# A change to a kernel

A Trainium2 kernel in Tile. Each change is traced through the code before it is run; then its result is given, and at the end why.

## The inputs

From the reference program:

~~~python
D_MODEL = 1024
BATCH = 1
SEQ = 1024
DEPTH = 1
DEC_BATCH = 1
DEC_SEQ = 512
PAST_LEN = 128
GRID_W = 64
N_MEM = 256
EPS = 1e-6
POOL_GROUPS = 4
POOL_GROUP_DIM = D_MODEL // 8
POOL_WIDTH = POOL_GROUPS * POOL_GROUP_DIM
POOL_WINDOWS = (2, 4, 8, 16)
N_HEADS = 8
N_KV_HEADS = 2
HEAD_DIM = 64
ATTN_WIDTH = N_HEADS * HEAD_DIM
KV_WIDTH = N_KV_HEADS * HEAD_DIM
AXIS_DIM = HEAD_DIM // 2
ROPE_THETA = 10000.0
Q_BLOCK = 128
N_X_HEADS = 4
X_HEAD_DIM = D_MODEL // 8
X_WIDTH = N_X_HEADS * X_HEAD_DIM
N_BRANCH = 3
BRANCH_WIDTH = 512
IN_WIDTHS = (POOL_WIDTH, POOL_WIDTH, ATTN_WIDTH, KV_WIDTH, KV_WIDTH, ATTN_WIDTH, X_WIDTH, X_WIDTH, N_BRANCH * D_MODEL)
IN_DIM = 2 * POOL_WIDTH + 2 * ATTN_WIDTH + 2 * KV_WIDTH + 2 * X_WIDTH + N_BRANCH * D_MODEL
kernel_name = "hybrid_pool_gqa_xattn_gated_encoder"
_drawn_inputs = setup_inputs
def setup_inputs(seed: int = 0) -> dict:
    key = jax.random.key(seed)
    ks = jax.random.split(key, 20)
    f32 = jnp.float32
    nrm = lambda k, shape, s: (jax.random.normal(k, shape, f32) * s).astype(f32)
    return {
        "x_prompt": nrm(ks[0], (BATCH, SEQ, D_MODEL), 1.0),
        "x_sample": nrm(ks[1], (DEC_BATCH, DEC_SEQ, D_MODEL), 1.0),
        "mem_prompt": nrm(ks[2], (BATCH, N_MEM, D_MODEL), 1.0),
        "mem_sample": nrm(ks[3], (DEC_BATCH, N_MEM, D_MODEL), 1.0),
        "ln_pre": 1.0 + nrm(ks[4], (D_MODEL,), 0.02),
        "ln_post": 1.0 + nrm(ks[5], (D_MODEL,), 0.02),
        "ln_mem": 1.0 + nrm(ks[6], (D_MODEL,), 0.02),
        "w_in": nrm(ks[7], (D_MODEL, IN_DIM), D_MODEL ** -0.5),
        "b_merge": nrm(ks[8], (N_BRANCH, D_MODEL), 0.01),
        "q_norm": 1.0 + nrm(ks[9], (HEAD_DIM,), 0.02),
        "k_norm": 1.0 + nrm(ks[10], (HEAD_DIM,), 0.02),
        "w_pool": nrm(ks[11], (POOL_GROUPS, POOL_GROUP_DIM, POOL_GROUP_DIM), POOL_GROUP_DIM ** -0.5),
        "pool_scale": 1.0 + nrm(ks[12], (POOL_WIDTH,), 0.1),
        "w_mem_kv": nrm(ks[13], (D_MODEL, 2 * X_WIDTH), D_MODEL ** -0.5),
        "w_branch": nrm(ks[14], (N_BRANCH, BRANCH_WIDTH, D_MODEL), BRANCH_WIDTH ** -0.5),
        "w_out": nrm(ks[15], (D_MODEL, D_MODEL), D_MODEL ** -0.5),
    }
def setup_inputs(seed=0):
    import zlib
    import numpy as np
    out = dict(_drawn_inputs(seed))
    spreads = {}
    factors = {'ln_pre': 2.683,
     'ln_post': 10.634,
     'ln_mem': 8.0,
     'b_merge': 23.477,
     'q_norm': 8.0,
     'k_norm': 8.0}
    for name, (base, spread) in spreads.items():
        noise = np.random.default_rng([zlib.crc32(name.encode()), seed]).standard_normal(out[name].shape)
        drawn = base * np.exp(spread * noise) if base else spread * noise
        out[name] = __import__('jax').numpy.asarray(drawn.astype(out[name].dtype))
    for name, factor in factors.items():
        out[name] = (out[name] * factor).astype(out[name].dtype)
    return out
~~~

## The kernel

This version passes the check below. Parts that the changes do not touch are left out, as marked.

~~~python
from contextlib import ExitStack
from functools import partial
from itertools import islice
import numpy as np
import concourse.bass as bass
import concourse.tile as tile
from concourse import mybir
from concourse._compat import with_exitstack
from concourse.masks import make_identity
F32 = mybir.dt.float32
F32R = mybir.dt.float32r
AF = mybir.ActivationFunctionType
ALU = mybir.AluOpType
AX = mybir.AxisListType
P = 128
D = 1024
KC = D // P
BLK = 512
TT = BLK // P
NH, NG, HD = 8, 2, 64
NXH, XHD, NMEM = 4, 128, 256
WINDOWS = (2, 4, 8, 16)
EPS = 1e-6
PAD = 8
OFF = dict(pool_in=0, pool_gate=512, q=1024, k=1536, v=1664, attn_gate=1792, xq=2304, x_gate=2816, merge=3328)
TILES = {}
def _name(key):
    TILES[key] = len(TILES)
for _f in ("pool_in", "pool_gate", "attn_gate", "xq", "x_gate", "q"):
# ... lines 30 to 50 left out
def encoder_kernel(ctx: ExitStack, tc, wt, xs, xts, mt, cols, rows, rope, edge, ys):
    nc = tc.nc
    v, act, pool, pe = nc.vector, nc.scalar, nc.gpsimd, nc.tensor
    const = ctx.enter_context(tc.tile_pool(name="const", bufs=1))
    sb = ctx.enter_context(tc.tile_pool(name="sb", bufs=1))
    st = ctx.enter_context(tc.tile_pool(name="st", bufs=8))
    ps = ctx.enter_context(tc.tile_pool(name="ps", bufs=1, space=bass.MemoryType.PSUM))
    dr = ctx.enter_context(tc.tile_pool(name="dr", bufs=1, space=bass.MemoryType.DRAM))
    count = [0]
    cost = [0.0]
    def nm(s):
        count[0] += 1
        return f"{s}_{count[0]}"
    def U(dt=F32, n=D):
        return sb.tile([P, D + 2 * PAD], dt, tag="u", bufs=NU, name=nm("u"))[:, :n]
    def M(dt=F32R):
        return sb.tile([P, 2048], dt, tag="med", bufs=NM, name=nm("med"))
    def HU(dt=F32):
        return sb.tile([P, BLK], dt, tag="hu", bufs=NHU, name=nm("hu"))
    def RAW():
        return sb.tile([P, D], F32, tag="raw", bufs=NRAW, name=nm("raw"))
    def A(dt=F32):
        return ps.tile([P, 1024], dt, tag="A", bufs=3, name=nm("A"))
    def B(dt=F32):
        return ps.tile([P, 512], dt, tag="B", bufs=2, name=nm("B"))
    def S(n):
        return st.tile([P, n], F32, tag=f"s{n}", bufs=3 if n == 16 else 8, name=nm("s"))
    def scratch(name, shape):
        return dr.tile(shape, F32, tag=name, bufs=1, name=name)
    def run(g):
        for _ in g:
            pass
    def weave(main, fill):
        owed = 0.0
        for more in main:
            owed += more
            while owed > 0:
                c = cost[0]
                if next(fill, fill) is fill:
                    owed = -1e30
                    break
                owed -= cost[0] - c
    def chain(*gs):
        for g in gs:
            yield from g
    def mm(out, l, r, **k):
        cost[0] += out.free_size() / 2.4
        pe.matmul(out, l, r, **k)
    def tr(out, x, i):
        cost[0] += 107 if i is ident else 56
        pe.transpose(out, x, i[:])
    def mm3(out, l, r, first, last, **k):
        mm(out, l[0], r[0], start=first, stop=False, **k)
        mm(out, l[0], r[1], start=False, stop=False, **k)
        mm(out, l[1], r[0], start=False, stop=last, **k)
    def load(out, src):
        return nc.sync.dma_start(out, src)
    colt = const.tile([P, 44], F32, name="colt")
    hbias = const.tile([P, 24], F32, name="hbias")
    ident = const.tile([P, P], F32, name="ident")
    make_identity(nc, ident)
    identr = const.tile([P, P], F32R, name="identr")
    v.tensor_copy(identr[:], ident[:])
    ones = const.tile([P, P], F32, name="ones")
    v.memset(ones[:], 1.0)
    mhalf = const.tile([P, 16], F32, name="mhalf")
    v.memset(mhalf[:], -0.5)
    ropet = const.tile([P, 2, 8, HD // 2], F32, name="ropet")
    gains = const.tile([P, 2, HD], F32, name="gains")
    edget = const.tile([P, 64], F32, name="edget")
    def late_constants():
        load(ropet[:].rearrange("p s t d -> p (s t d)"), rope)
        load(gains[:].rearrange("p i d -> p (i d)"), rows[0:1, D:D + 128].partition_broadcast(P))
        v.tensor_scalar_mul(gains[:, 0], gains[:, 0], HD ** -0.5)
        load(edget[:], edge)
    def lo_of(out, x, hi):
        v.tensor_tensor(out, x, hi.bitcast(F32), op=ALU.subtract)
    def split(hi, lo, x):
        act.activation(hi, x, AF.Copy)
        lo_of(lo, x, hi)
    def WT():
        return [sb.tile([P, D], F32R, tag=t, bufs=NW, name=nm(t)) for t in ("whi", "wlo")]
    def SUM():
        return sb.tile([P, D], F32, tag="sum", bufs=2, name=nm("sum"))
    def weights(*key, pieces=1):
        raw = RAW()
        load(raw[:], wt[TILES[key]])
        hi, lo = WT()
        with tc.high_priority(AHEAD):
            for i in range(pieces):
                s = slice(i * D // pieces, (i + 1) * D // pieces)
                split(hi[:, s], lo[:, s], raw[:, s])
        return lambda s: (hi[:, s], lo[:, s])
    def rstd_of(ss):
        pool.tensor_scalar(ss, ss, EPS, 1.0, op0=ALU.add, op1=ALU.mult)
        n = ss.free_size()
        for i in range(0, n, 4):
            j = slice(i, min(i + 4, n))
            pool.tensor_tensor(ss[:, j], ss[:, j], mhalf[:, :j.stop - i], op=ALU.pow)
    def mean_squares(sq, out):
        b = B()
        for t in range(TT):
            for i, x in enumerate(sq):
                mm(b[:, 2 * t:2 * t + 2], x[:, t * P:(t + 1) * P], ones[:, :2], start=i == 0, stop=i == len(sq) - 1)
        act.activation(out, b[:, :2 * TT].rearrange("p (t s) -> p t s", s=2)[:, :, 0], AF.Copy)
    def squares(x):
        sq, a = M(F32), HU()
        act.activation(sq[:], x, AF.Square, scale=D ** -0.5)
        v.tensor_tensor(sq[:, :D], sq[:, :D], sq[:, D:], op=ALU.add)
        v.tensor_tensor(a[:], sq[:, :BLK], sq[:, BLK:D], op=ALU.add)
        return a
    def spread(r, out=None):
        dg = U()[:, :BLK]
        shape = [P, TT, P]
        v.tensor_tensor(dg.rearrange("p (t m) -> p t m", t=TT), ident[:].unsqueeze(1).broadcast_to(shape),
                        r.unsqueeze(2).broadcast_to(shape), op=ALU.mult)
        b = B()
        cost[0] += 3 * BLK / 2.4
        mm(b[:], ones[:], dg, start=True, stop=True)
        if out is None:
            return b[:]
        with tc.high_priority(EVAC):
            act.activation(out, b[:], AF.Copy)
    def parts_of(h, c, x):
        t = M()
        tv = t[:].rearrange("p (c s n) -> p c s n", c=2, s=2)
        split(tv[:, :, 0], tv[:, :, 1], x.rearrange("p (c n) -> p c n", c=2))
        for i in range(2):
            h[c + i] = tv[:, i, 0], tv[:, i, 1]
    def long_h(xt, h):
        h += [[None] * 4 for _ in range(7)]
        xv = xt.rearrange("p (k t) -> p k t", k=KC)
        q = [[M(F32) for _ in range(2)] for _ in range(2)]
        for j in range(2):
            for i in range(2):
                load(q[i][j][:].rearrange("p (c n) -> p c n", c=4), xv[:, i * 4:i * 4 + 4, j * BLK:(j + 1) * BLK])
        yield
        r, sp, sq = S(16), [], []
        for j in range(2):
            sq.append([squares(q[i][j][:]) for i in range(2)])
            yield
        for j in range(2):
# ... lines 193 to 195 left out
            yield
            sp.append(HU())
            spread(rj, sp[j][:])
            yield
        b11, b12, b21, b22 = [[q[i][j][:, :D], q[i][j][:, D:]] for i in range(2) for j in range(2)]
        def scaled(i, j):
            for c in range(4):
                x = q[i][j][:, c * BLK:(c + 1) * BLK]
                v.scalar_tensor_tensor(x, x, colt[:, i * 4 + c:i * 4 + c + 1], sp[j][:], op0=ALU.mult, op1=ALU.mult)
        def put(k, x):
            for c in range(2):
                parts_of(h[k], 2 * c, x[c])
        def difference(out, a, b):
            for c in range(2):
                v.tensor_tensor(out[c], a[c], b[c], op=ALU.subtract)
        scaled(0, 0)
        put(0, b11)
        yield
        scaled(1, 0)
        put(1, b21)
        yield
        scaled(0, 1)
        scaled(1, 1)
        yield
        t3, t4 = (U(), U()), (U(), U())
        difference(t3, b22, b12)
        for c in range(2):
            v.tensor_tensor(b11[c], t3[c], b11[c], op=ALU.add)
        put(2, b11)
        difference(b12, b22, b11)
        put(3, b12)
        put(4, t3)
        put(5, b22)
        difference(t4, b21, b11)
        put(6, t4)
    def short_h(xt, h):
        x = [U() for _ in range(4)]
        r, sp = S(16), HU()
        for c in range(4):
            load(x[c], xt[:, c * D:(c + 1) * D])
        yield
        sums = []
        for c in range(2):
            a = RAW()
            act.activation(a[:], x[2 * c], AF.Square, scale=D ** -0.5)
            b = RAW()
            act.activation(b[:], x[2 * c + 1], AF.Square, scale=D ** -0.5)
            v.tensor_tensor(a[:], a[:], b[:], op=ALU.add)
            v.tensor_tensor(a[:, :BLK], a[:, :BLK], a[:, BLK:], op=ALU.add)
            sums.append(a)
        yield
        mean_squares(sums, r[:, :TT])
        rstd_of(r[:, :TT])
        yield
        spread(r[:, :TT], sp[:])
        yield
        for k in range(KC):
            xk = x[k // 2][:, k % 2 * BLK:(k % 2 + 1) * BLK]
            v.scalar_tensor_tensor(xk, xk, colt[:, k:k + 1], sp[:], op0=ALU.mult, op1=ALU.mult)
        h += [None] * KC
        yield
        for c in range(4):
            parts_of(h, 2 * c, x[c])
    def products(pairs, h, n, background, twins=0):
        ops, raw, sums = {}, {}, {}
        steps = [(p, j) for j in range(4) for p in range(twins)] + \
                [(p, j) for p in range(twins, len(pairs)) for j in range(4)]
        def additions(p):
            r0, r1 = raw[p]
            a11, a12, a21, a22 = r0[:, :BLK], r0[:, BLK:], r1[:, :BLK], r1[:, BLK:]
            ta, tb = (SUM(), SUM()) if p != 1 or not twins else (U()[:], U()[:])
            s2, s1, s3, s4 = ta[:, :BLK], ta[:, BLK:], tb[:, :BLK], tb[:, BLK:]
            with tc.high_priority(AHEAD):
                v.tensor_tensor(s1, a21, a22, op=ALU.add)
                v.tensor_tensor(s2, s1, a11, op=ALU.subtract)
                v.tensor_tensor(s3, a11, a21, op=ALU.subtract)
                v.tensor_tensor(s4, a12, s2, op=ALU.subtract)
            sums[p] = ta, tb
        def prepare():
            for p, j in steps:
                if j == 0:
                    raw[p] = RAW(), RAW() if p != 1 or not twins else U()
                    for r, key in zip(raw[p], pairs[p]):
                        load(r[:], wt[TILES[key]])
                if j == (1 if p < twins else 0):
                    additions(p)
                x = (raw[p][0][:], *[t[:] for t in sums[p]], raw[p][1][:, BLK:])[j] if j else raw[p][0][:]
                hi, lo = [w[:, :x.free_size()] for w in WT()]
                with tc.high_priority(AHEAD):
                    split(hi, lo, x)
                for k in range(2 if j < 3 else 1):
                    ops[p, 2 * j + k] = [w[:, k * BLK:(k + 1) * BLK] for w in (hi, lo)]
                yield
        prep = prepare()
        done = 0
        def ready(i):
            nonlocal done
            while done < i and next(prep, prep) is not prep:
                done += 1
        banks = [{} for _ in pairs]
        kept = {}
        def keep(k, b):
            kept[k] = HU()
            with tc.high_priority(EVAC):
                act.activation(kept[k][:, :n], b, AF.Copy)
        for at, (p, j) in enumerate(steps):
            take = pairs[p][2]
            def both(i, j, b, k):
                take(i, j, b, kept.pop((p, k))[:, :n])
            ready(at + LOOK)
            for i in (2 * j, 2 * j + 1)[:2 if j < 3 else 1]:
                bank = "XYXZXZX"[i]
                start = bank not in banks[p]
                if start:
                    banks[p][bank] = (A() if bank == "X" else B())[:, :n]
                b = banks[p][bank]
                w = ops.pop((p, i))
                for c in range(4):
                    s = slice(c * P, (c + 1) * P)
                    mm3(b, (w[0][:, s], w[1][:, s]), h[i][c], start and c == 0, c == 3,
                        skip_group_check=True)
                    if c == 1:
                        yield
# ... lines 319 to 328 left out
                elif i == 5:
                    both(0, 1, b, "p16")
                else:
                    take(1, 0, b, None)
                next(background, None)
                yield
    def plain(pairs, h, background, bank):
        for k0, k1, take in pairs:
            for i, key in enumerate((k0, k1)):
                w, b = weights(*key), bank(i)
                for k in range(KC):
                    mm3(b[:], w(slice(k * P, (k + 1) * P)), h[k], k == 0, k == KC - 1)
                    if k == 3:
                        next(background, None)
                        yield
                take(i, 0, b[:], None)
                next(background, None)
                yield
    def single(i):
        return B()
    def either(i):
        return (A() if i % 2 else B())[:, :BLK]
    def summed(b, s, out=None):
        if s is None and out is None:
            return b
        out = s if out is None else out
        with tc.high_priority(EVAC):
            if s is None:
                act.activation(out, b, AF.Copy)
            else:
                v.tensor_tensor(out, b, s, op=ALU.add)
        return out
    def group(g):
        T = xs[g].shape[0]
# ... lines 363 to 369 left out
        if T == 1024:
            kt = [[sb.tile([P, 1024], F32R, tag="kt", bufs=4, name=nm("kt")) for _ in range(2)] for _ in range(NG)]
            vt = sb.tile([P, 8, NG, 2, HD], F32R, tag="vt", bufs=1, name=nm("vt"))
        else:
            kt = [sb.tile([P, D], F32R, tag="sum", bufs=2, name=nm("kt")) for _ in range(NG)]
            kt = [[t[:, s * BLK:(s + 1) * BLK] for s in range(2)] for t in kt]
            vt = M()[:, :D].rearrange("p (t g s d) -> p t g s d", t=TT, g=NG, s=2)
        tasks = []
        def background():
            while True:
                for t in tasks[:2 if T == 512 else 1]:
                    if next(t, t) is t:
                        tasks.remove(t)
                yield
        def two_wide(dt=F32, n=D):
            if T == 1024:
                return [U(dt, n) for _ in range(2)]
            t = M(dt)
            return [t[:, :D], t[:, D:]]
        def wide(n=D):
            return U(n=n) if T == 1024 else M(F32)[:, :n]
        def to_scratch(field, c0):
            def take(i, j, b, s):
                x = summed(b, s, HU()[:, :n] if s is None else None)
                nc.sync.dma_start(sc[field][c0 + i][:, j * n:(j + 1) * n], x)
            return take
        def silu_of(x, out):
            with tc.high_priority(EVAC):
                t = HU()[:, :n]
                act.activation(t, x, AF.Tanh, scale=0.5)
                v.scalar_tensor_tensor(out, t, 1.0, x, op0=ALU.add, op1=ALU.mult)
        def silu_to_scratch(field, c0):
            def take(i, j, b, s):
                x = summed(b, s)
                o = HU()[:, :n]
                silu_of(x, o)
                nc.sync.dma_start(sc[field][c0 + i][:, j * n:(j + 1) * n], o)
            return take
        def gate_to_scratch(m, c0):
            def take(i, j, b, s):
                x = summed(b, s)
                o = HU()[:, :n] if s is None else s
                with tc.high_priority(EVAC):
                    act.activation(o, x, AF.Tanh, scale=0.5, bias=hbias[:, m * 8 + c0 + i:m * 8 + c0 + i + 1])
                nc.sync.dma_start(sc["merge"][m][c0 + i][:, j * n:(j + 1) * n], o)
            return take
        def room(got, k, n=D):
            if k not in got:
                while len(tasks) > (0 if T == 1024 else 2):
                    next(bg)
                got[k] = two_wide(n=n)
            return got[k]
        def kv_taker():
            got = {}
            def take(i, j, b, s):
                summed(b, s, room(got, 0)[i][:, j * n:(j + 1) * n])
                if (i, j) == (1, 0):
                    tasks.extend(kv_tail(got[0], bb, kt, vt, wide, two_wide) for bb in range(nb))
            return take
        def q_taker(qp):
            got = {}
            def take(i, j, b, s):
                summed(b, s, room(got, 0)[i][:, j * n:(j + 1) * n])
                if (i, j) == (1, 0):
                    tasks.extend(q_tail(got[0], qp, bb, sc["q"], two_wide) for bb in range(nb))
            return take
        def pool_takers(pp):
            got = {}
            def take_in(i, j, b, s):
                summed(b, s, room(got, 0, D + 2 * PAD)[i][:, PAD + j * n:PAD + (j + 1) * n])
            def take_gate(i, j, b, s):
                silu_of(summed(b, s), room(got, 1)[i][:, j * n:(j + 1) * n])
                if (i, j) == (1, 0):
                    tasks.extend(pool_tail(pp * 2 + c, got[0][c], got[1][c], T, sc["br0"], wide, two_wide) for c in range(2))
            return take_in, take_gate
        def two(f, take):
            return [((f, c), (f, c + 1), take(f, c)) for c in (0, 2)]
        def pooled(c):
            a, b = pool_takers(c // 2)
            return [(("pool_in", c), ("pool_in", c + 1), a), (("pool_gate", c), ("pool_gate", c + 1), b)]
# ... lines 450 to 456 left out
        bg = background()
        def drained(g):
            yield from g
            while tasks:
                next(bg)
                yield
# ... lines 463 to 537 left out
        raw, w = HU(), HU(F32R)
# ... lines 539 to 570 left out
    def mem_phase(mkd, mvd, others):
        raw, mh, ml = [M(F32) for _ in range(2)], [], []
# ... lines 573 to 579 left out
        for i in range(4):
            x = raw[i // 2][:, i % 2 * D:(i % 2 + 1) * D]
            hi, lo = sb.tile([P, 1024], F32R, tag="kt", bufs=4, name=nm("mh")), U(F32R)
# ... lines 583 to 594 left out
        def keys(c):
            w = ws.pop(0) if ws else weights("mk", c)
            for k in range(KC):
                mm3(b[c], w(slice(k * P, (k + 1) * P)), m[k], k == 0, k == KC - 1)
        def evacuate(c):
            t, hi, lo = HU(), HU(F32R), HU(F32R)
            with tc.high_priority(EVAC):
                v.tensor_tensor(t[:], b[c], sp[:], op=ALU.mult)
                split(hi[:], lo[:], t[:])
            for g in range(2):
                for s, x in enumerate((hi, lo)):
                    o = s * D + c * NMEM
                    nc.sync.dma_start(mkd[g][:, o:o + NMEM], x[:, g * NMEM:(g + 1) * NMEM].bitcast(F32))
# ... lines 608 to 627 left out
        for kk in range(4):
            w = weights("mv", kk)
            for i in range(2):
                k = kk * 2 + i
                for t in range(TT):
                    ts = slice(t * P, (t + 1) * P)
                    mm3(b[t], (m[k][0][:, ts], m[k][1][:, ts]), w(slice(i * 512, (i + 1) * 512)), k == 0, k == KC - 1)
            next(others, None)
            yield
        for t in range(TT):
            hi, lo = HU(F32R), HU(F32R)
            with tc.high_priority(EVAC):
                act.activation(hi[:], b[t], AF.Copy, scale=r[:, t:t + 1])
                v.scalar_tensor_tensor(lo[:], b[t], r[:, t:t + 1], hi[:].bitcast(F32), op0=ALU.mult, op1=ALU.subtract)
            for s, x in enumerate((hi, lo)):
                o = s * D + t % 2 * BLK
                nc.sync.dma_start(mvd[t // 2][:, o:o + BLK], x[:].bitcast(F32))
    def split_pair(x):
        t = M()
        tv = t[:].rearrange("p (c s n) -> p c s n", c=2, s=2)
        xv = x.rearrange("p (c n) -> p c n", c=2)
        split(tv[:, :, 0], tv[:, :, 1], xv)
        return [(tv[:, c, 0], tv[:, c, 1]) for c in range(2)]
    def from_scratch(field, bs, dt=F32):
        t = M(F32)
        for c in range(4):
            load(t[:, c * BLK:(c + 1) * BLK], field[c][:, bs])
        return t
    def attention(b, sc, kt, vt):
        bs = slice(b * BLK, (b + 1) * BLK)
        qd, gd, out = sc["q"], sc["attn_gate"], sc["br1"]
        nch = KC
        units = [(jp, hd, j) for jp in range(TT // 2) for hd in range(NH) for j in range(2)]
        state = {}
        def ahead(i):
            jp, hd, j = units[i]
            for k, x in ((3, 0), (1, 1)):
                if i == 0 or (i + k) % (2 * NH) == 0 and i + k < len(units):
                    at = 0 if i == 0 else jp + 1
                    if x == 0:
                        state["q", at] = M()
                    load(state["q", at][:, x * D:(x + 1) * D].bitcast(F32), qd[b * TT + at * 2 + x][:])
        def scores(i):
            jp, hd, j = units[i]
            g = hd // (NH // NG)
            q = state["q", jp][:, j * D + hd * P:j * D + (hd + 1) * P]
            a = A()
            for n in range(2):
                ns = slice(n * 512, n * 512 + 512)
                mm(a[:, ns], q, kt[g][0][:, ns], start=True, stop=False)
                mm(a[:, ns], q, kt[g][1][:, ns], start=False, stop=True)
            mx, sm, rc = S(1), S(1), S(1)
            with tc.high_priority(PMAX):
                v.reduce_max(mx[:], a[:], axis=AX.X, negate=True)
                p = U()
                act.activation(p, a[:], AF.Exp, bias=mx[:], accum_out=sm[:])
            v.reciprocal(rc[:], sm[:])
            pool.tensor_scalar(p, p, rc[:], 1.0, op0=ALU.mult, op1=ALU.mult)
            state[i] = p
        def turn(i):
            jp, hd, j = units[i]
            p = state.pop(i)
            if j == 0:
                state["pt", i // 2] = M()[:], M()[:]
            pv = [t.rearrange("p (c j n) -> p c j n", c=nch, j=2) for t in state["pt", i // 2]]
            tp = A()
            for c in range(nch):
                tr(tp[:, c * P:(c + 1) * P], p[:, c * P:(c + 1) * P], ident)
            tv = tp[:].rearrange("p (c n) -> p c n", c=nch)
            with tc.high_priority(PTURN):
                split(pv[0][:, :, j], pv[1][:, :, j], tv)
        def values(i):
            jp, hd, j = units[i]
            g = hd // (NH // NG)
            if j == 0:
                state["o"] = B()
            o, pts = state["o"], state["pt", i // 2]
            for c in range(j * nch // 2, (j + 1) * nch // 2):
                for s in range(2):
                    mm(o[:, :256], vt[:, c, g].rearrange("p s d -> p (s d)"), pts[s][:, c * 256:(c + 1) * 256],
                       start=(c == 0 and s == 0), stop=(c == nch - 1 and s == 1))
            if j == 0:
                return
            del state["pt", i // 2]
            gated(state, jp, hd, o, gd, out, b)
        return [(ahead, scores, turn, values, i, 2560) for i in range(len(units))]
    def pairs_of(sc, kt, vt):
        qd, gd, out = sc["q"], sc["attn_gate"], sc["br1"]
        units = [(jp, hd) for jp in range(TT // 2) for hd in range(NH)]
        state = {}
        def ahead(i):
            jp, hd = units[i]
            for k, x in ((2, 0), (1, 1)):
                if i == 0 or (i + k) % NH == 0 and i + k < len(units):
                    at = 0 if i == 0 else jp + 1
                    if x == 0:
                        state["q", at] = M()
                    load(state["q", at][:, x * D:(x + 1) * D].bitcast(F32), qd[at * 2 + x][:])
        def scores(i):
            jp, hd = units[i]
            g = hd // (NH // NG)
            a, p = A(), U()
            mx, sm, rc = S(2), S(2), S(2)
            for j in range(2):
                q, ns = state["q", jp][:, j * D + hd * P:j * D + (hd + 1) * P], slice(j * BLK, (j + 1) * BLK)
                mm(a[:, ns], q, kt[g][0], start=True, stop=False)
                mm(a[:, ns], q, kt[g][1], start=False, stop=True)
            with tc.high_priority(PMAX):
                v.reduce_max(mx[:], a[:].rearrange("p (j n) -> p j n", j=2), axis=AX.X, negate=True)
                for j in range(2):
                    ns = slice(j * BLK, (j + 1) * BLK)
                    act.activation(p[:, ns], a[:, ns], AF.Exp, bias=mx[:, j:j + 1], accum_out=sm[:, j:j + 1])
            v.reciprocal(rc[:], sm[:])
            for j in range(2):
                ns = slice(j * BLK, (j + 1) * BLK)
                pool.tensor_scalar(p[:, ns], p[:, ns], rc[:, j:j + 1], 1.0, op0=ALU.mult, op1=ALU.mult)
            state[i] = p
        def turn(i):
            p, tp, pt = state[i], A(), M()
            for c in range(4):
                for j in range(2):
                    tr(tp[:, c * 256 + j * P:c * 256 + (j + 1) * P], p[:, j * BLK + c * P:j * BLK + (c + 1) * P], ident)
            with tc.high_priority(PTURN):
                split(pt[:, :D], pt[:, D:], tp[:])
            state[i] = pt
        def values(i):
            jp, hd = units[i]
            o, pt = B(), state.pop(i)
            for c in range(4):
                for s in range(2):
                    mm(o[:, :256], vt[:, c, hd // (NH // NG)].rearrange("p s d -> p (s d)"),
                       pt[:, s * D + c * 256:s * D + (c + 1) * 256], start=(c == 0 and s == 0), stop=(c == 3 and s == 1))
            gated(state, jp, hd, o, gd, out, 0)
        return [(ahead, scores, turn, values, i, 2560) for i in range(len(units))]
    def gated(state, jp, hd, o, gd, out, b):
        r = slice((hd % 2) * 64, (hd % 2) * 64 + 64)
        c, cs = hd // 2, slice(b * BLK + jp * 256, b * BLK + jp * 256 + 256)
        if hd % 2 == 0:
            state["ot"] = HU(), HU()
            load(state["ot"][1][:, :256], gd[c][:, cs])
        ot, gt = state["ot"]
        with tc.high_priority(EVAC):
            act.activation(ot[r, :256], o[64:128, :256], AF.Copy)
            v.tensor_tensor(ot[r, :256], o[0:64, :256], ot[r, :256], op=ALU.add)
        if hd % 2:
            pool.tensor_tensor(ot[:, :256], ot[:, :256], gt[:, :256], op=ALU.mult)
            finished.append((out[c][:, cs], ot[:, :256]))
    finished = []
    def stream(units):
        n = len(units)
        for i in range(-2, n + LAG + VLAG):
            more = units[min(max(i, 0), n - 1)][5] * SHARE / 3 * (1 + (i >= n))
            late = finished[:]
            finished.clear()
            for k, lag in enumerate((-2, 0, LAG, LAG + VLAG)):
                if 0 <= i - lag < n:
                    units[i - lag][k](units[i - lag][4])
                if k > 0 and i >= 0:
                    yield more
            for out, x in late:
                nc.sync.dma_start(out, x)
        for out, x in finished:
            nc.sync.dma_start(out, x)
    def cross(b, sc, mkd, mvd):
        bs = slice(b * BLK, (b + 1) * BLK)
        xqd, gd, out = sc["xq"], sc["x_gate"], sc["br2"]
        state = {}
        def ahead(c):
            xf, xq = HU(), U(F32R)
            load(xf[:], xqd[c][:, bs])
            qh, ql = xq[:, 0:BLK], xq[:, BLK:2 * BLK]
            act.activation(qh, xf[:], AF.Copy, scale=XHD ** -0.5)
            v.scalar_tensor_tensor(ql, xf[:], XHD ** -0.5, qh.bitcast(F32), op0=ALU.mult, op1=ALU.subtract)
            if c in (0, 2):
                k, src = ("mk", mkd) if c == 0 else ("mv", mvd)
                t = M()
                load(t[:].bitcast(F32), src[:])
                state[k] = [t[:, i * D:(i + 1) * D] for i in range(2)]
            state["q", c] = qh, ql
        def scores(c):
            mk = state["mk"]
            qh, ql = state.pop(("q", c))
            a = A()
            ms_ = slice(c * NMEM, (c + 1) * NMEM)
            for t in range(TT):
                ts = slice(t * P, (t + 1) * P)
                mm3(a[:, t * 256:(t + 1) * 256], (qh[:, ts], ql[:, ts]), (mk[0][:, ms_], mk[1][:, ms_]), True, True)
            mx, sm, rc = S(4), S(4), S(4)
            v.reduce_max(mx[:], a[:].rearrange("p (t n) -> p t n", t=TT), axis=AX.X, negate=True)
            p = U()
            for t in range(TT):
                ns = slice(t * 256, t * 256 + 256)
                act.activation(p[:, ns], a[:, ns], AF.Exp, bias=mx[:, t:t + 1], accum_out=sm[:, t:t + 1])
            v.reciprocal(rc[:], sm[:])
            for t in range(TT):
                ns = slice(t * 256, t * 256 + 256)
                pool.tensor_scalar(p[:, ns], p[:, ns], rc[:, t:t + 1], 1.0, op0=ALU.mult, op1=ALU.mult)
            state[c] = p
        def turn(c):
            p = state[c]
            tp = A()
            for m in range(2):
                for t in range(TT):
                    tr(tp[:, m * 512 + t * P:m * 512 + (t + 1) * P], p[:, t * 256 + m * P:t * 256 + (m + 1) * P], ident)
            pt = M()
            split(pt[:, 0:1024], pt[:, 1024:2048], tp[:])
            state[c] = pt
        def values(c):
            pt, mv = state.pop(c), state["mv"]
            o = B()
            for m in range(2):
                s = slice(m * 512 + c * XHD, m * 512 + (c + 1) * XHD)
                mm3(o[:], (mv[0][:, s], mv[1][:, s]), (pt[:, m * 512:(m + 1) * 512], pt[:, 1024 + m * 512:1024 + (m + 1) * 512]), m == 0, m == 1)
            g = HU()
            load(g[:], gd[c][:, bs])
            with tc.high_priority(EVAC):
                v.tensor_tensor(g[:], o[:], g[:], op=ALU.mult)
            finished.append((out[c][:, bs], g[:]))
        return [(ahead, scores, turn, values, c, 3410) for c in range(NXH)]
    def branches(b, sc, merged):
        bs = slice(b * BLK, (b + 1) * BLK)
        raw, gates, acc = {}, {}, []
        order = (0, 2, 1)
        steps = [(n, d) for n in order for d in range(KC)]
        def chunk(n, c):
            if c == 0:
                raw[n] = M(F32)
            load(raw[n][:, c * BLK:(c + 1) * BLK], sc[f"br{n}"][c][:, bs])
        def gate(i):
            if i < len(steps):
                gates[i] = HU()
                load(gates[i][:], sc["merge"][steps[i][0]][steps[i][1]][:, bs])
        def rest():
            for i, (n, d) in enumerate(steps):
                if d == 0:
                    t = raw.pop(n)
                    br = split_pair(t[:, :D]) + split_pair(t[:, D:])
                gate(i + 2)
                if d >= 4 and n != order[-1]:
                    chunk(order[order.index(n) + 1], d - 4)
                yield from merge(n, d, gates.pop(i), br, acc, merged if n == order[-1] else None)
        return [partial(chunk, order[0], c) for c in range(4)] + [partial(gate, i) for i in range(2)], rest()
    def led(g, total, first):
        for i, x in enumerate(g):
            if 0 <= i - total + len(first) < len(first):
                first[i - total + len(first)]()
            yield x
    def block(g, b, sc, last, merged=None):
        bs = slice(b * BLK, (b + 1) * BLK)
        if merged is None:
            merged = []
            first, rest = branches(b, sc, merged)
            for f in first:
                f()
            yield from rest
        yield from out_phase(merged, xs[g][bs, :], ys[g][bs, :], last)
    def merge(n, d, sg, br, acc, merged):
        if not acc:
            acc += [M(F32), M(F32)]
        if d % 2 == 0:
            held[:] = [weights("branch", n, d // 2)]
        w, pj = held[0], either(d) if bare else B()
        for k in range(4):
            mm3(pj[:], w(slice((d % 2) * 512 + k * P, (d % 2) * 512 + (k + 1) * P)), br[k], k == 0, k == 3)
        yield
        at = acc[d // 4][:, (d % 4) * BLK:(d % 4 + 1) * BLK]
        with tc.high_priority(EVAC):
            o = at if n == 0 else sg[:]
            v.scalar_tensor_tensor(o, sg[:], 1.0, pj[:], op0=ALU.add, op1=ALU.mult)
        if n > 0:
            pool.tensor_tensor(at, at, sg[:], op=ALU.add)
        if merged is not None and d % 2:
            merged.extend(split_pair(acc[d // 4][:, (d % 4 - 1) * BLK:(d % 4 + 1) * BLK]))
        yield
    held = []
    def out_phase(merged, src, dst, last):
# ... lines 904 to 906 left out
        lnpost = U()
        load(lnpost, rows[0:1, 0:D].partition_broadcast(P))
        v.tensor_scalar_mul(lnpost, lnpost, 0.25)
        def finish(i):
            ss = S(2)
            v.reduce_sum(ss[:], ssq[:, 2 * i:2 * i + 2, :2], axis=AX.X)
            rstd_of(ss[:])
            with tc.high_priority(-LATER):
                for j in range(2):
                    t = 2 * i + j
                    x = U()
                    load(x, src[t * P:(t + 1) * P, :])
                    v.scalar_tensor_tensor(x, yv[i][:, j], ss[:, j:j + 1], x, op0=ALU.mult, op1=ALU.add)
                    nc.sync.dma_start(dst[t * P:(t + 1) * P, :], x)
        def evacuate(t, n, src, q):
            junk = HU()
            with tc.high_priority(EVAC):
                v.tensor_tensor(yv[t // 2][:, t % 2, n], src, lnpost[:, n], op=ALU.mult)
                act.activation(junk[:, :src.free_size()], src, AF.Square, scale=0.25 * D ** -0.5, accum_out=ssq[:, t, q:q + 1])
        for half in range(1 if last else 2):
            o = [B(), B()] if half else [a[:, i * BLK:(i + 1) * BLK] for a in (A(),) for i in range(2)]
            o += [a[:, i * BLK:(i + 1) * BLK] for a in (A(),) for i in range(2)]
            n = slice(half * BLK, half * BLK + BLK)
# ... lines 930 to 941 left out
        if last:
            av = A()[:].rearrange("p (t n) -> p t n", t=TT)
            for c in range(2):
                w = weights("out", 0, c)
                for kk in range(4):
                    k, s = c * 4 + kk, slice(kk * 256, kk * 256 + 256)
                    for t in range(TT):
                        ts = slice(t * P, (t + 1) * P)
                        mm3(av[:, t], (merged[k][0][:, ts], merged[k][1][:, ts]), w(s),
                            k == 0 and t % 2 == 0, k == KC - 1 and t % 2 == 1)
                    yield
            for t in range(TT):
# ... lines 954 to 958 left out
    def ending(merged, src, dst, yv, ssq, lnpost):
# ... lines 960 to 962 left out
        v.reduce_sum(part[:], ssq[:, :, :2], axis=AX.X)
        pool.tensor_scalar(part[:], part[:], EPS, 1.0, op0=ALU.add, op1=ALU.mult)
        for t in range(TT):
            x = U()
            load(x, src[t * P:(t + 1) * P, :])
            o = either(t)[:, :256]
            for k in range(KC):
# ... lines 970 to 973 left out
            y, ss, junk = yv[t // 2][:, t % 2], S(1), HU()
            act.activation(junk[:, :256], o, AF.Square, scale=0.25 * D ** -0.5, accum_out=ss[:])
            v.tensor_tensor(y[:, cs], o, lnpost[:, cs], op=ALU.mult)
            pool.tensor_scalar(ss[:], ss[:], part[:, t:t + 1], 1.0, op0=ALU.add, op1=ALU.mult)
            pool.tensor_tensor(ss[:], ss[:], mhalf[:, :1], op=ALU.pow)
            for n in (slice(0, 512), slice(512, D)):
                v.scalar_tensor_tensor(x[:, n], y[:, n], ss[:], x[:, n], op0=ALU.mult, op1=ALU.add)
                nc.sync.dma_start(dst[t * P:(t + 1) * P, n], x[:, n])
    act.activation(mhalf[:, :1], mhalf[:, 1:2], AF.Copy)
    mkd, mvd = [[scratch(f"{n}_{g}", [P, 2 * D]) for g in range(2)] for n in ("mk", "mv")]
    h, hs = [], []
    ops = long_h(xts[1], h)
    run(mem_phase(mkd, mvd, ops))
    run(ops)
    v.tensor_scalar_mul(hbias[:], colt[:, 16:40], 0.5)
    late_constants()
    sc, kt, vt, pairs, bg, tasks, drained = group(1)
    pre = short_h(xts[0], hs)
    run(products(pairs[:-4], h, BLK, bg, 2))
    tasks.append(islice(pre, 5))
    run(drained(products(pairs[-4:], h, BLK, bg)))
    run(pre)
    scs, kts, vts, pairs, bg, _, drained = group(0)
    run(plain(pairs[0], hs, bg, either))
    merged = []
    fill = drained(plain(pairs[1], hs, bg, single))
    units = [u for b in range(2) for u in attention(b, sc, kt, vt)]
    units += [u for b in range(2) for u in cross(b, sc, mkd[1], mvd[1])]
    units += pairs_of(scs, kts, vts) + cross(0, scs, mkd[0], mvd[0])
    bare = False
    first, rest = branches(0, sc, merged)
    fill = chain(led(fill, len(pairs[1]) * 4, first), rest)
    weave(stream(units), fill)
    bare = True
    run(fill)
    run(block(1, 0, sc, False, merged))
    run(block(1, 1, sc, False))
    run(block(0, 0, scs, True))
LAG, VLAG, SHARE, LOOK, WAIT = 2, 2, 0.66, 1, 6
AHEAD, EVAC, PMAX, PTURN, LATER = 120, 200, 150, 150, 200
NU, NM, NHU, NRAW, NW = 7, 14, 8, 3, 2
def _pack(w_in, w_mem_kv, w_branch, w_out, w_pool):
    perm = np.concatenate([np.arange(0, HD, 2), np.arange(1, HD, 2)])
    def heads(off, n):
        return np.concatenate([off + h * HD + perm for h in range(n)])
    def fm(w, off):
        return w[:, off:off + P].reshape(KC, P, P).transpose(1, 0, 2).reshape(P, D)
    def rowsof(w, k0, nk):
        return w[k0 * P:(k0 + nk) * P].reshape(nk, P, -1).transpose(1, 0, 2).reshape(P, -1)
    wt = np.zeros((len(TILES), P, D), np.float32)
    for key, i in TILES.items():
        f = key[0]
        if f in ("pool_in", "pool_gate", "attn_gate", "xq", "x_gate", "v"):
            wt[i] = fm(w_in, OFF[f] + key[1] * P)
        elif f == "merge":
            wt[i] = fm(w_in, OFF[f] + key[1] * D + key[2] * P)
        elif f == "q":
            wt[i] = fm(w_in[:, heads(OFF["q"], NH)], key[1] * P)
        elif f == "k":
            wt[i] = fm(w_in[:, heads(OFF["k"], NG)], 0)
        elif f == "branch":
            n, dp = key[1], key[2]
            w = w_branch[n][:, dp * 256:(dp + 1) * 256].reshape(4, P, 2, P)
            wt[i] = w.transpose(1, 2, 0, 3).reshape(P, D)
        elif f == "out":
            wt[i] = rowsof(w_out[:, 512 + key[1] * 256:768 + key[1] * 256], key[2] * 4, 4)
        elif f == "half":
            wt[i] = rowsof(w_out[:, key[1] * 512:(key[1] + 1) * 512], key[2] * 2, 2)
        elif f == "mk":
            wt[i] = fm(w_mem_kv, key[1] * P)
        elif f == "mv":
            wt[i] = rowsof(w_mem_kv[:, 512:], key[1] * 2, 2)
        elif f == "pool":
            wt[i, :, :512] = w_pool.transpose(1, 0, 2).reshape(P, 512)
    return wt, perm
def kernel(**inputs):
    import concourse.bacc as _bacc
    import concourse.tile as _tile
    from concourse.bass_utils import run_bass_kernel_spmd as _run
    a = {k: np.asarray(x) for k, x in inputs.items()}
    wt, perm = _pack(a["w_in"], a["w_mem_kv"], a["w_branch"], a["w_out"], a["w_pool"])
    cols = np.concatenate([a["ln_pre"].reshape(8, P).T, a["ln_mem"].reshape(8, P).T, a["b_merge"].reshape(24, P).T,
                           a["pool_scale"].reshape(4, P).T], axis=1)
    rows = np.concatenate([a["ln_post"], a["q_norm"][perm], a["k_norm"][perm]])[None]
    f = np.float32
    t = np.arange(1024)
    inv = f(10000.0) ** (-np.arange(0, 32, 2, dtype=f) / f(32))
    ang = np.concatenate([(t // 64).astype(f)[:, None] * inv, (t % 64).astype(f)[:, None] * inv], axis=-1)
    c, s = np.cos(ang), np.sin(ang)
    rope = np.stack([c, s]).reshape(2, 8, P, HD // 2).transpose(2, 0, 1, 3).reshape(P, 512)
    edge = np.ones((4, 2, 8), f)
    for g, w in enumerate(WINDOWS):
        for i in range(w // 2):
            edge[g, 0, i] = f(w) / f(i + w // 2)
# ... lines 1068 to 1070 left out
    def turned(x):
        n = x.shape[0]
        return x.T.reshape(8, P, n).transpose(1, 0, 2).reshape(P, 8 * n)
    ins = {"wt": wt, "xt_sample": turned(a["x_sample"][0]), "xt_prompt": turned(a["x_prompt"][0]),
           "mt": np.concatenate([a[k][0].T.reshape(8, P, 256).transpose(1, 0, 2) for k in ("mem_sample", "mem_prompt")], axis=2).reshape(P, 4096),
           "x_sample": a["x_sample"][0], "x_prompt": a["x_prompt"][0],
# ... lines 1077 to 1079 left out
    h = {k: nc.dram_tensor(k, x.shape, mybir.dt.from_np(x.dtype), kind="ExternalInput").ap() for k, x in ins.items()}
    y = {k: nc.dram_tensor(k, (n, D), F32, kind="ExternalOutput").ap() for k, n in (("y_sample", 512), ("y_prompt", 1024))}
# ... lines 1082 to 1088 left out
~~~

## The check

Each version is built for the chip and then run in the instruction-level simulator with its race detector on. The run must end, and the outputs must be finite and agree with the reference within bounds. A version can fail by a data race, a semaphore race, a deadlock, NaN or inf, wrong values, a read of memory that it has not written, or a refusal by the build. The simulator fills memory that was never written with NaN and refuses most reads of bytes that still belong to an earlier tile. Tile gives a tile its slot at its first write; tiles of one tag take their slots in the order in which the code first writes them, while other ready work may be reordered; a deadlock over slots is found when the kernel is built. The race detector takes semaphore waits and drains, with what follows from them, as order. Queue order serves between TensorE's matmuls and transposes, except in the row-tile case below; on another engine it does not order a compute instruction's write after an earlier compute instruction's read, whatever the distance. It also counts as data races, when nothing orders them, two engines on one PSUM bank and 32-partition quadrant, reads included; two matmuls from different row tiles of one tiling mode into one bank and quadrant; and two Pool instructions in which different Q7 cores both read or both write the same 16 partitions, the cores being counted from each operand's start partition. A wait on an engine's compute instruction covers its earlier compute instructions. Most reads of SBUF or PSUM bytes last written under another tensor's name are refused, padding included.

## Change 1, to the kernel above

~~~diff
--- before.py
+++ after.py
@@ -217,17 +217,18 @@
         scaled(0, 1)
         scaled(1, 1)
         yield
-        t3, t4 = (U(), U()), (U(), U())
-        difference(t3, b22, b12)
+        difference(b12, b22, b12)
         for c in range(2):
-            v.tensor_tensor(b11[c], t3[c], b11[c], op=ALU.add)
+            v.tensor_tensor(b11[c], b12[c], b11[c], op=ALU.add)
         put(2, b11)
-        difference(b12, b22, b11)
-        put(3, b12)
-        put(4, t3)
+        t = U(), U()
+        difference(t, b22, b11)
+        put(3, t)
+        put(4, b12)
         put(5, b22)
-        difference(t4, b21, b11)
-        put(6, t4)
+        t = U(), U()
+        difference(t, b21, b11)
+        put(6, t)
     def short_h(xt, h):
         x = [U() for _ in range(4)]
         r, sp = S(16), HU()
@@ -256,14 +257,15 @@
         yield
         for c in range(4):
             parts_of(h, 2 * c, x[c])
-    def products(pairs, h, n, background, twins=0):
+    def products(pairs, h, n, background, early=False):
         ops, raw, sums = {}, {}, {}
-        steps = [(p, j) for j in range(4) for p in range(twins)] + \
-                [(p, j) for p in range(twins, len(pairs)) for j in range(4)]
+        steps = [(p, j) for p in range(len(pairs)) for j in range(4)]
+        if early:
+            steps.insert(1, steps.pop(4))
         def additions(p):
             r0, r1 = raw[p]
             a11, a12, a21, a22 = r0[:, :BLK], r0[:, BLK:], r1[:, :BLK], r1[:, BLK:]
-            ta, tb = (SUM(), SUM()) if p != 1 or not twins else (U()[:], U()[:])
+            ta, tb = SUM(), SUM()
             s2, s1, s3, s4 = ta[:, :BLK], ta[:, BLK:], tb[:, :BLK], tb[:, BLK:]
             with tc.high_priority(AHEAD):
                 v.tensor_tensor(s1, a21, a22, op=ALU.add)
@@ -274,10 +276,11 @@
         def prepare():
             for p, j in steps:
                 if j == 0:
-                    raw[p] = RAW(), RAW() if p != 1 or not twins else U()
-                    for r, key in zip(raw[p], pairs[p]):
-                        load(r[:], wt[TILES[key]])
-                if j == (1 if p < twins else 0):
+                    raw[p] = [RAW()]
+                    load(raw[p][0][:], wt[TILES[pairs[p][0]]])
+                if j == (early and p < 2):
+                    raw[p].append(RAW())
+                    load(raw[p][1][:], wt[TILES[pairs[p][1]]])
                     additions(p)
                 x = (raw[p][0][:], *[t[:] for t in sums[p]], raw[p][1][:, BLK:])[j] if j else raw[p][0][:]
                 hi, lo = [w[:, :x.free_size()] for w in WT()]
@@ -684,16 +687,20 @@
             v.reciprocal(rc[:], sm[:])
             pool.tensor_scalar(p, p, rc[:], 1.0, op0=ALU.mult, op1=ALU.mult)
             state[i] = p
+        def hand(i):
+            p = state[i]
+            state[i] = U(F32R)
+            act.dma_start(state[i].bitcast(F32), p)
         def turn(i):
             jp, hd, j = units[i]
             p = state.pop(i)
             if j == 0:
                 state["pt", i // 2] = M()[:], M()[:]
             pv = [t.rearrange("p (c j n) -> p c j n", c=nch, j=2) for t in state["pt", i // 2]]
-            tp = A()
+            tp = A(F32R)
             for c in range(nch):
-                tr(tp[:, c * P:(c + 1) * P], p[:, c * P:(c + 1) * P], ident)
-            tv = tp[:].rearrange("p (c n) -> p c n", c=nch)
+                tr(tp[:, c * P:(c + 1) * P], p[:, c * P:(c + 1) * P], identr)
+            tv = tp[:].bitcast(F32).rearrange("p (c n) -> p c n", c=nch)
             with tc.high_priority(PTURN):
                 split(pv[0][:, :, j], pv[1][:, :, j], tv)
         def values(i):
@@ -710,7 +717,7 @@
                 return
             del state["pt", i // 2]
             gated(state, jp, hd, o, gd, out, b)
-        return [(ahead, scores, turn, values, i, 2560) for i in range(len(units))]
+        return [(ahead, scores, turn, values, hand, i, 2560) for i in range(len(units))]
     def pairs_of(sc, kt, vt):
         qd, gd, out = sc["q"], sc["attn_gate"], sc["br1"]
         units = [(jp, hd) for jp in range(TT // 2) for hd in range(NH)]
@@ -758,7 +765,7 @@
                     mm(o[:, :256], vt[:, c, hd // (NH // NG)].rearrange("p s d -> p (s d)"),
                        pt[:, s * D + c * 256:s * D + (c + 1) * 256], start=(c == 0 and s == 0), stop=(c == 3 and s == 1))
             gated(state, jp, hd, o, gd, out, 0)
-        return [(ahead, scores, turn, values, i, 2560) for i in range(len(units))]
+        return [(ahead, scores, turn, values, None, i, 2560) for i in range(len(units))]
     def gated(state, jp, hd, o, gd, out, b):
         r = slice((hd % 2) * 64, (hd % 2) * 64 + 64)
         c, cs = hd // 2, slice(b * BLK + jp * 256, b * BLK + jp * 256 + 256)
@@ -776,13 +783,13 @@
     def stream(units):
         n = len(units)
         for i in range(-2, n + LAG + VLAG):
-            more = units[min(max(i, 0), n - 1)][5] * SHARE / 3 * (1 + (i >= n))
+            more = units[min(max(i, 0), n - 1)][6] * SHARE / 3 * (1 + (i >= n))
             late = finished[:]
             finished.clear()
-            for k, lag in enumerate((-2, 0, LAG, LAG + VLAG)):
-                if 0 <= i - lag < n:
-                    units[i - lag][k](units[i - lag][4])
-                if k > 0 and i >= 0:
+            for k, lag in enumerate((-2, 0, LAG, LAG + VLAG, 1)):
+                if 0 <= i - lag < n and units[i - lag][k]:
+                    units[i - lag][k](units[i - lag][5])
+                if 0 < k < 4 and i >= 0:
                     yield more
             for out, x in late:
                 nc.sync.dma_start(out, x)
@@ -843,7 +850,7 @@
             with tc.high_priority(EVAC):
                 v.tensor_tensor(g[:], o[:], g[:], op=ALU.mult)
             finished.append((out[c][:, bs], g[:]))
-        return [(ahead, scores, turn, values, c, 3410) for c in range(NXH)]
+        return [(ahead, scores, turn, values, None, c, 3410) for c in range(NXH)]
     def branches(b, sc, merged):
         bs = slice(b * BLK, (b + 1) * BLK)
         raw, gates, acc = {}, {}, []
@@ -989,7 +996,7 @@
     late_constants()
     sc, kt, vt, pairs, bg, tasks, drained = group(1)
     pre = short_h(xts[0], hs)
-    run(products(pairs[:-4], h, BLK, bg, 2))
+    run(products(pairs[:-4], h, BLK, bg, True))
     tasks.append(islice(pre, 5))
     run(drained(products(pairs[-4:], h, BLK, bg)))
     run(pre)
@@ -1009,7 +1016,7 @@
     run(block(1, 0, sc, False, merged))
     run(block(1, 1, sc, False))
     run(block(0, 0, scs, True))
-LAG, VLAG, SHARE, LOOK, WAIT = 2, 2, 0.66, 1, 6
+LAG, VLAG, SHARE, LOOK, WAIT = 3, 2, 0.66, 1, 6
 AHEAD, EVAC, PMAX, PTURN, LATER = 120, 200, 150, 150, 200
 NU, NM, NHU, NRAW, NW = 7, 14, 8, 3, 2
 def _pack(w_in, w_mem_kv, w_branch, w_out, w_pool):
~~~

### Trace

1. Hunks in order.
 - `long_h`: `t3`/`t4` go. `b12` is overwritten in place, and two successive `t = U(), U()` pairs use tag "u" (7 slots).
 - `products`: `twins` becomes `early`. The step order, the RAW order (3 slots), SUM (2 slots) and the U substitutes change.
 - `attention`: new `hand`, a U(F32R) tile and an ACT-queue DMA. `turn` uses `A(F32R)` and `identr`.
 - Unit tuples become seven long. `stream` gains lag 1, index 4.
 - `cross` and `pairs_of` carry `None`.
 - The call passes `True`. LAG goes 2 to 3.

2. `long_h` algebra. Before: t3 = b22−b12, b11 = t3+b11, h3 = b22−b11, h4 = t3, h5 = b22, h6 = b21−b11. After: b12 = b22−b12, b11 = b12+b11, h3 = t = b22−b11, h4 = b12, h5 = b22, h6 = b21−b11. Does anything read the old b12 later? `put(4, b12)` wants the difference, and no other reader follows. `difference(b12, b22, b12)` is an exact alias within one VectorE instruction. Two SBUF inputs there start at partition 0, the same quadrant. Values are the same.

3. `long_h` slots. `put` takes two M tiles for each k, so h takes 14, with 4 more for q, against NM=14. Through put(4), q (4) + 10 = 14. The first tile of put(5) needs a release: q01 (b12) is last read by put(4), so it is free. The second needs another: b22 is read by that very put. b11 and b21 are last read by `difference(t, b21, b11)`, later in the code. That difference needs only U slots and values already made, so it may go ahead and free q00 and q10. Its U slots: the first pair is released after put(3), whose M tiles are the 11th and 12th and fit. No cycle.

4. `products` steps. `steps.insert(1, steps.pop(4))` gives (0,0),(1,0),(0,1),(0,2),(0,3),(1,1),(1,2),(1,3),(2,0)... The test `j == (early and p < 2)`: p=0 and p=1 compare j with True, so at j=1; p=2 compares with False, so at j=0; `early=False` compares with 0. Each p therefore runs `additions` exactly once and before `sums[p]` is indexed at j=1. At j=0 of p=0 and p=1 under `early`, only `raw[p][0]` is touched. At j=3 `raw[p][1]` exists.

5. RAW by hand. raw[0][0] slot 0, raw[1][0] slot 1, raw[0][1] slot 2. The fourth, raw[1][1], comes at (1,1): slot 0 was last read by `additions(0)`, so it is free. (2,0) takes raw[2][0] and raw[2][1]: raw[0][1] was last read at (0,3), raw[1][0] by `additions(1)`. SUM: sums[0] is last read at (0,2), sums[1] first written at (1,1). All fit.

6. PSUM in `products`. With p0 and p1 both open: X0 and X1 on A (3 slots), Y0, Y1, then Z0 on B (2 slots). Does Z0 need Y0 released? The evacuation lines are partly left out, but the old order (0,0),(1,0),(0,1) asked for the same third B. The new order then closes p0 before Z1 opens, so it holds no more than the old one. U demand early falls, since `raw[1][1]`, `ta`, `tb` no longer take it.

7. `stream` indices. Attention tuple: 0 ahead, 1 scores, 2 turn, 3 values, 4 hand, 5 argument, 6 cost. The reads `[6]` and `[5]` match for all three makers. `units[i - lag][k]` is `None` only at k=4, where the guard skips it. Yields stay at three per iteration by `0 < k < 4`. Last trip i = n+4: values(n−1), lag 5, runs. Order for unit u: scores at u, hand at u+1, turn at u+3. So `state.pop(i)` in `turn` always receives the handed tile.

8. `hand` operands. `act.dma_start(state[i].bitcast(F32), p)` is F32 to F32, no cast, SBUF to SBUF, from ACT: the Trainium skill's DMA page ties casts to GpSimd, and none occurs. `p` has all 1024 columns written by Exp, then scaled by Pool; the destination has all 1024 columns written, under its own name, before `turn`. Tile sees DMA read and write of both tiles. An F32R tile filled through an F32 view already appears in `state["q", at]...bitcast(F32)`, which matmuls read.

9. `turn` types. `tp = A(F32R)`, input F32R, identity `identr` F32R. The PSUM page states that transposes write the input dtype uncast, so 4-byte elements move; 1024 columns are 8 transposes of 128, none crossing a bank. `tp[:].bitcast(F32)` keeps the tile's name. Question: are unrounded bits kept by an F32R transpose? The Trainium skill says uncast for the write; it does not speak of F32R rounding on the read. If p were rounded there, `split` would lose its low half, a small error in the softmax weights. This remains the numeric doubt.

10. U slots in the stream. Iteration 4: live p3, h1, h2; p4 makes 4; turn(1) frees h1; h3. Steady peak is 5 of 7. Attention into cross: iteration 62 live {p61,h60,h59}, xq0, p62, then h59 goes and h61 comes; iteration 63 reaches 6; iteration 64 holds p63, h62, h61, xq0, xq1, xq2, and p64 makes 7. xq0 frees after its matmuls, h61 after turn(61), before h63. Inside cross: xq i..i+2 and p i−3..i is 7 with xq_i released before p_i is written. It fits without background U use. The tails' own U use is left out; `two_wide` and `wide` take M for T=512.

11. M and order effects of LAG. pt lives VLAG as before; q ends at scores; `mv`, and the T=512 `vt`, live one iteration longer. Iteration 70: mv0, mk, mv1, q, three pt = 7, the same peak as before. The `br1`/`br2` stores move one iteration later. Would `chunk` in the fill read `br2` in code order before its store? Cross stores for b=0 now come at iterations 70 to 73. How far the fill is by then depends on `pairs[1]`, in lines left out, so no verdict can rest on it.

12. ACT neighbours. The new DMA on ACT waits for Pool's scaling of p, whose inputs come earlier; turn and Exp after it do not feed it. No ring of waits. HWDGE descriptors are few: 128 rows of 4 KiB.

13. Weighing. No certain fault followed. The riskiest new access is the F32R transpose of the handed tile, closed by `state[i] = U(F32R)` with its full-width DMA and by transposes writing uncast. Remaining doubts are the U room at the cross boundary with unseen tails, and the later stores against the fill. The forecast is a run that ends with matching values.

Verdict before the run: it passes the check (chance of passing: 73 in 100).

### Result

The version passed the check. It also gave the right result on a Trainium2 chip.

## Why change 1 passed

A near version deadlocked:

~~~text
DeadlockException: Deadlock detected!
Tile med_93_536 (needed by I-537, InstActivation from kernel.py::129) is waiting for a slot of tag 'med' of pool 'sb' (bufs=14); all of that tag's slots are held by med_19_137, med_67_383, med_68_386, med_74_425, med_75_428, med_82_503, med_83_506, med_86_513, med_87_516, med_88_519, med_89_522, med_90_525, med_91_528, med_92_533.
Tile whi_158_954 (needed by I-956, InstActivation from kernel.py::129) is waiting for a slot of tag 'whi' of pool 'sb' (bufs=2); all of that tag's slots are held by whi_134_803, whi_151_925.
[cut]
~~~

From that version to this one:

~~~diff
--- before.py
+++ after.py
@@ -227,6 +227,7 @@
         put(4, b12)
         put(5, b22)
-        difference(b21, b21, b11)
-        put(6, b21)
+        t = U(), U()
+        difference(t, b21, b11)
+        put(6, t)
     def short_h(xt, h):
         x = [U() for _ in range(4)]
~~~

The place most easily broken is the end of `long_h`, in tag "med". `bufs=14` must carry four q tiles and the 14 tiles of seven `put` calls. All 14 tiles of h stay wanted, since every later pair in `products` reads them, so every q tile must be free by the second tile of `put(6, ...)`.

Here `difference(t, b21, b11)` writes into two U tiles. It is the last read of b11 and b21, so both q tiles free, whatever `put(6, t)` still waits for; b12 frees after `put(4, b12)` and b22 after `put(5, b22)`. Four slots come back for the four tiles of the last two puts.

The near version wrote `difference(b21, b21, b11)` and `put(6, b21)`. The second tile of that put must be allocated while b21 is still its input: 14 + 1 = 15 against 14. Its message fits: `med_93_536` waits for an activation, and 13 of the 14 holders run from `med_67_383` to `med_92_533`, the finished h tiles. The other, `med_19_137`, is likely b21's q tile. The `whi` wait likely follows from it. The rule is in the code and the message. The kernel before the change was protected by the U pair `t4`.

The trace in hindsight. The forecast was right. Step 3 decided it: it counted 4 + 10 = 14 and saw that the difference into U releases b11 and b21 before the last puts. Step 13 nevertheless named the F32R transpose as the riskiest access.

Step 10 is false in "Steady peak is 5 of 7": in code order iteration 4 holds h1, h2, p3, p4, then h2, p3, p4, h3, which is 4. Its cross count of 6 at iteration 63 holds; the 7 still counts xq0, which is released before p64 is written.

The result settles the doubts of steps 9, 10 and 11 for this version: matching values, enough U slots, and stores that serve the fill. Steps 6 and 11 rested partly on left-out lines.

To carry over. When a change turns a temporary into an in-place write, count the slots at the last tile made from it: the source tile still holds one while that tile is allocated.
